# A change to a kernel

A Trainium2 kernel in raw Bass. Each change is traced through the code before it is run; then its result is given, and at the end why.

## The inputs

From the reference program:

~~~python
D_MODEL = 1024
BATCH = 1
SEQ = 512
DEPTH = 4
N_MIXERS = 3
D_FF = 4 * D_MODEL
Q_BLOCK = 128
ROPE_BASE = 10000.0
EPS = 1e-6
NEG_INF = -1e30
MLA_HEADS = 8
MLA_Q_RANK = 256
MLA_KV_RANK = 128
MLA_NOPE = 128
MLA_ROPE = 64
MLA_V = 128
SB_HEADS = 16
SB_HEAD_DIM = D_MODEL // SB_HEADS
RET_HEADS = 4
RET_KEY_DIM = D_MODEL // RET_HEADS
RET_VAL_DIM = 2 * D_MODEL // RET_HEADS
RET_CHUNK = 128
N_MLA_LAYERS = (DEPTH + 2) // 3
N_SB_LAYERS = (DEPTH + 1) // 3
N_RET_LAYERS = DEPTH // 3
DEPTH_2 = 1
HEAD_DIM = 64
ROPE_DIMS = HEAD_DIM // 4
ROPE_THETA = 500000.0
NORM_EPS = 1e-6
NEG_INF_2 = -1e30
NSA_HEADS = 8
NSA_KV_GROUPS = 2
NSA_Q_PER_KV = NSA_HEADS // NSA_KV_GROUPS
CMP_BLOCK = 32
CMP_STRIDE = 16
CMP_HIDDEN = 256
SLC_BLOCK = 64
SLC_TOPN = 16
FORCE_SCORE = 1e3
WIN = 512
NSA_QBLOCK = 64
DIL_PATTERNS = ((128, 1), (512, 4), (2048, 16))
DIL_GROUPS = len(DIL_PATTERNS)
DIL_HEADS_PER_GROUP = 4
DIL_WIDTH = DIL_HEADS_PER_GROUP * HEAD_DIM
DIL_BLOCK = 128
def setup_inputs(seed=0):
    out = dict(first_inputs(seed))
    for name, value in second_inputs(seed + 1).items():
        if name != "x":
            out[name + "_2"] = value
    return out
def setup_inputs(seed=0):
    import zlib
    import numpy as np
    out = dict(_drawn_inputs(seed))
    spreads = {}
    factors = {'mla_q_norm': 4.087,
     'ret_gn_g': 2.841,
     'norm1_g_2': 5.163,
     'nsa_q_norm_2': 8.0,
     'nsa_k_norm_2': 8.0,
     'cmp_pe_k_2': 8.0,
     'cmp_pe_v_2': 7.553,
     'dil_q_norm_2': 8.0,
     'dil_k_norm_2': 8.0,
     'norm2_g_2': 13.544}
    for name, (base, spread) in spreads.items():
        noise = np.random.default_rng([zlib.crc32(name.encode()), seed]).standard_normal(out[name].shape)
        drawn = base * np.exp(spread * noise) if base else spread * noise
        out[name] = __import__('jax').numpy.asarray(drawn.astype(out[name].dtype))
    for name, factor in factors.items():
        out[name] = (out[name] * factor).astype(out[name].dtype)
    return out
~~~

## The kernel

This version passes the check below. Parts that the changes do not touch are left out, as marked.

~~~python
from collections import Counter, namedtuple
from contextlib import ExitStack
import numpy as np
import concourse.bass as bass
from concourse import mybir
T = 512
D = 1024
P = 128
C = D // P
TB = T // P
FF = 4 * D
LAYERS = 4
# ... lines 13 to 19 left out
SB_H, SB_D = 16, 64
# ... lines 21 to 90 left out
STICK = (((0, 3, 0), (0, 1, P)), ((1, 3, 0), (1, 1, P)), ((0, 2, 0), (1, 2, 2 * P)), ((0, 0, 0),), ((1, 0, 0),))
PAIR = len(STICK)
Seg = namedtuple("Seg", "products keys mask values")
Row = namedtuple("Row", "segs gate ok group qb start stop dest out_lo out_n")
def build(nc, wstream, u_rows, v_rows, ada, ada_first, vecs, mats, phase, x_in, positions, out, stages):
# ... lines 96 to 99 left out
    with ctx:
# ... lines 101 to 169 left out
        s_hlow = sem("input_low")
# ... lines 171 to 233 left out
        s_logh = sem("log_high")
# ... lines 235 to 291 left out
        def nsa_pairs():
            pairs = []
            for j in range(4):
                for qb in range(TB):
                    q = slice(qb * P, qb * P + P)
                    n = (qb + 1) * P
                    for br in range(3):
                        pair = []
                        for g in range(NSA_G):
# ... lines 301 to 312 left out
                            pair.append(Row([seg], gates[:, qb, 3 * hd + br:3 * hd + br + 1], ok, j, qb,
                                            br == 0, br == 2, arena16[:, j] if qb == TB - 1 and br == 2 else None,
                                            64 * g, 64))
                        pairs.append(pair)
            return pairs
        def dil_pairs():
            pairs = []
            for c in range(2):
                for qb in range(TB):
                    q = slice(qb * P, qb * P + P)
                    n = (qb + 1) * P
                    pair = []
                    for odd in range(2):
# ... lines 326 to 332 left out
                        pair.append(Row(segs, None, None, 4 + c, qb, True, True,
                                        arena16[:, 8 + c] if qb == TB - 1 else None, 64 * odd, 64))
                    pairs.append(pair)
# ... lines 336 to 342 left out
        stick_soft = [y[:, 4 + i, :] for i in range(4)]
        stick_log16 = arena16[:, 28:28 + 2 * PAIR]
        stick_a = arena[:, 28 + 2 * PAIR:28 + 4 * PAIR, :]
# ... lines 346 to 348 left out
        stick_at = {(c, kb): (u, slice(at, at + T - kb * P)) for u, unit in enumerate(STICK) for c, kb, at in unit}
# ... lines 350 to 431 left out
            for k in range(C):
                if k == C - 2:
                    stream(0, 2)
                sp.dma_start(ada_early[:, k, :], ada_first[k]).then_inc(s_adae[k], 16)
            stream(2, RING)
            def late(c):
                if c >= 2:
                    sp.wait_ge(s_adas, EARLY_SUMS + c - 1)
                sp.dma_start(ada_late[:, c % 2, :], ada_first[C + c]).then_inc(s_adaw[c % 2], 16)
            at = 0
            for n, (kind, layer) in enumerate(stages):
                end = at + slots_of((kind, layer))
                if kind == "ffn" and layer < last_layer:
                    stream(at, at + 2)
                    stream_with_ada(at + 2, layer * ADA_GROUPS * C)
                    at += 2 + ADA_GROUPS * C
                elif kind in PHASE_WIDTHS:
                    if n:
                        stream(at, at + RING)
                    at += RING
                    if n:
                        sp.wait_ge(s_x, C * n)
                    lo = PHASE_OFFSET.get(kind, 0)
                    wide = sum(PHASE_WIDTHS[kind].values())
                    sp.dma_start(pc[:, lo:lo + wide], phase[kind]).then_inc(s_phase, 16)
                    if kind in ("mla", "ret"):
                        sp.dma_start(pc[:, 6 * T:7 * T].bitcast(i32), positions.to_broadcast([P, T]))\
                            .then_inc(s_phase, 16)
                if n == 0:
                    late(0)
                    late(1)
                    stream(at, at + 9)
                    at += 9
                    for c in range(2, 10):
                        late(c)
                    for c in range(10, 16):
                        if c in (10, 12, 14, 15):
                            stream(at, at + 1)
                            at += 1
                        late(c)
                stream(at, end, s_wlow if kind == "peer" else s_used)
                at = end
            sp.wait_ge(s_sparse, 1)
            for m in range(C):
                sp.wait_ge(s_x, C * (x_updates(stages) - 1) + m + 1)
                sp.dma_start(out[:, m, :], x[:, m, :]).then_inc(s_out, 16)
            sp.wait_ge(s_out, 16 * C)
        @block.gpsimd
        def _(pool):
            def weights_low(j, loops=0):
                pool.wait_ge(s_whigh, loops + (j + 1))
                nc.gpsimd.tensor_tensor(halves[:, j % RING, 1, :], ring[:, j % RING, :], halves[:, j % RING, 0, :],
                                        ALU.subtract).then_inc(s_wlow, 1)
            pool.dma_start(vec[:, :], vecs).then_inc(s_vec, 16)
            pool.dma_start(x[:, :, :], x_in).then_inc(s_const, 16)
            pool.dma_start(mat[:, :, :], mats).then_inc(s_const, 16)
            nc.gpsimd.memset(ones[:, :], 1.0).then_inc(s_ones, 1)
            nc.gpsimd.memset(epsb[:, :], EPS).then_inc(s_ones, 1)
            nc.gpsimd.memset(eps_weighted[:, :], EPS * W_SCALE ** 2).then_inc(s_ones, 1)
            nc.gpsimd.memset(ones16, 1.0).then_inc(s_ones, 1)
            def lows(lo, hi):
                whole = max(hi - lo, 0) // RING
                if whole:
                    with pool.Fori(0, whole) as i:
                        for j in range(RING):
                            weights_low(lo + j, i * RING)
                for n in range(lo + whole * RING, hi):
                    weights_low(n)
            done, end, updates = 0, 0, 0
            for n, stage in enumerate(stages):
                if n:
                    lows(done, end + AHEAD)
                squares = y if stage[0] == "peer" else h
                for k in (0, 2) if n not in GROWN else ():
                    pool.wait_ge(s_xsq, C * (n - len(GROWN) if n > 1 else n) + k + 2)
                    nc.gpsimd.tensor_tensor(squares[:, k, :], squares[:, k, :], squares[:, k + 1, :],
                                            ALU.add).then_inc(s_first_pairs, 1)
                if n == 0:
                    lows(0, AHEAD)
                done = max(done, end + AHEAD)
                if stage[0] == "sb":
                    lows(done, end + 24 + AHEAD)
                    done = end + 24 + AHEAD
                    for n in range(SB_H // 2 * PAIR):
                        pool.wait_ge(s_logh, n + 1)
                        pair = stick_log16[:, PAIR * (n // PAIR % 2) + n % PAIR]
                        nc.gpsimd.tensor_tensor(pair[:, 1], stick_soft[n % 4], pair[:, 0], ALU.subtract)\
                            .then_inc(s_logl, 1)
                end += slots_of(stage)
                if stage[0] in ("nsa", "peer"):
                    continue
                ahead = FIRST if n + 1 in GROWN else AHEAD
                lows(done, end + ahead)
# ... lines 525 to 530 stand in the diff
            lows(done, first + SPLIT_AHEAD)
            step = 0
            def gather(n):
                if n == 0:
                    pool.wait_ge(s_index, 1)
                if n == 1:
                    pool.wait_ge(s_chosen, TB)
                if n >= GATHERS:
                    pool.wait_ge(s_step, n - GATHERS + 1)
                if n < 2 * SPARSE:
                    table = u_rows if n < SPARSE else v_rows
                    index = bass.IndirectOffsetOnAxis(ap=column(free_u32, n % SPARSE), axis=0)
                    nc.gpsimd.indirect_dma_start(gathered[n % GATHERS], None, table, index)\
                        .then_inc(s_rows[n % GATHERS], 16)
            for n in range(GATHERS):
                gather(n)
            for stretch, count in enumerate(STEPS):
                slots = E2_PART - U1_FIRST if stretch == 0 else E2_PART
                part = (0, 1, None, 2, None, 3, None)[stretch]
                for s in range(slots):
                    if part is not None:
                        block_ = min((2 * s * BLOCKS + slots) // (2 * slots) + 2, BLOCKS)
                        pool.wait_ge(s_hot, 2 * (BLOCKS * part + block_))
                    if first + s + SPLIT_AHEAD < n_slots:
                        weights_low(first + s + SPLIT_AHEAD)
                    for _ in due(s, LAST_STEPS if stretch == 6 else slots, count) if s < LAST_STEPS or stretch < 6 else ():
                        gather(step + GATHERS)
                        step += 1
                first += slots
        @block.tensor
        def _(pe):
            seen = Counter()
            def bank():
                t = seen["tile"]
                if t >= LIN_BANKS:
                    pe.wait_ge(s_evac, t - LIN_BANKS + 1)
                seen["tile"] += 1
                return ps[:, t % LIN_BANKS, :]
            def slot():
                n = seen["slot"]
                pe.wait_ge(s_wlow, n + 1)
                seen["slot"] += 1
                return n % RING
            def wait(s, key, n=0):
                seen[key] += n
                if seen[key]:
                    pe.wait_ge(s, seen[key])
            def sum_squares(squares, stat=None, n=T):
                b = bank()
                for k, sq in enumerate(squares):
                    wait(s_sq, "sq", 1)
                    mm = nc.tensor.matmul(b[:, 0:n], ones[:, :] if stat is None else stat, sq,
                                          start=(k == 0), stop=(k == len(squares) - 1))
                mm.then_inc(s_tile, 1)
            def token_means(squares, place, first, last, done=s_mean):
                for tb in range(TB):
                    mm = nc.tensor.matmul(ps[:, place, tb:tb + 1], squares[:, tb * P:tb * P + P], ones[:, 0:1],
                                          start=(first and tb == 0), stop=last, skip_group_check=True)
                if last:
                    mm.then_inc(done, 1)
            def token_norms(place, inverse=mean_inv):
                seen["minv"] += 1
                pe.wait_ge(s_minv, seen["minv"])
                for tb in range(TB):
                    mm = nc.tensor.matmul(ps[:, place, tb * P:tb * P + P], inverse[:, tb:tb + 1].to_broadcast([P, P]),
                                          ident, start=True, stop=True)
                mm.then_inc(s_norms, 1)
            def input_means(squares, place):
                for k in range(0, C, 2):
                    if k < 4:
                        wait(s_first_pairs, "first_pairs", 1)
                    else:
                        wait(s_last_pairs, "last_pairs", 1)
                    token_means(squares[:, k, :], place, k == 0, k == C - 2)
            def input_norm(squares, places=IN_NORM):
                if seen["x"] // C in GROWN:
                    token_norms(places[1], next_inv)
                    return
                input_means(squares, places[0])
                token_norms(places[1])
# ... lines 611 to 637 left out
            def first_tiles():
                banks, places = [bank() for _ in range(begun_tiles())], [slot() for _ in range(begun_tiles())]
                for k in range(C):
                    wait(s_hlow, "hlow", 1)
# ... lines 642 to 813 left out
            def stick_breaking():
# ... lines 815 to 820 left out
                def logits(p, units, head=0):
                    for u in units:
                        n = PAIR * p + u
                        if n >= 6:
                            pe.wait_ge(s_stick, n - 5)
                    def score(u, c, kb, at):
                        half = slice(64 * c, 64 * c + 64)
                        nc.tensor.matmul(ps[:, (PAIR * p + u) % 6, at:at + T - kb * P],
                                         arena[half, 8 + p, kb * P:kb * P + P], arena[half, p, kb * P:T],
                                         start=(at == 0), stop=False, skip_group_check=True)
                    def fill(u, at):
                        return nc.tensor.matmul(ps[:, (PAIR * p + u) % 6, at:at + P], ident16, fill16, start=False,
# ... lines 833 to 847 left out
                def logs(p, c, kb):
                    unit, cols = stick_at[c, kb]
                    return [stick_log16[:, PAIR * (p % 2) + unit, i, cols] for i in range(2)]
                def suffix(p, u):
                    pe.wait_ge(s_logl, PAIR * p + max(u, 2) + 1)
                    b = ps[:, (PAIR * p + u) % 6, :]
# ... lines 854 to 860 left out
                def mixed(p):
                    pe.wait_ge(s_stick, PAIR * p + PAIR)
                    if p >= 2:
                        pe.wait_ge(s_o, p - 1 + seen["group"])
                    for kb in range(TB):
                        for c in range(2):
                            unit, cols = stick_at[c, kb]
                            mm = nc.tensor.matmul(ps[64 * c:64 * c + 64, 6 + p % 2, kb * P:T],
                                                  nat(kb)[:, (2 * p + c) * 64:(2 * p + c) * 64 + 64],
                                                  stick_a[:, PAIR * (p % 2) + unit, cols],
                                                  start=(kb == 0), stop=(kb == TB - 1), skip_group_check=True)
                    mm.then_inc(s_pv, 1)
                for p in range(SB_H // 2 + 1):
                    last = p == SB_H // 2
# ... lines 875 to 890 left out
                seen["group"] += SB_H // 2
# ... lines 892 to 928 left out
            def pair_rows(pairs, places, fill):
# ... lines 930 to 932 left out
                for i in range(n + lag + 1):
# ... lines 934 to 944 left out
                    if lag <= i < n + lag:
                        pair = pairs[i - lag]
                        at = 0
                        for s in range(len(pair[0].segs)):
                            for c, row in enumerate(pair):
# ... lines 950 to 960 left out
                            at += pair[0].segs[s].keys
                    fill(i, 1)
                    if i >= lag + 1:
                        pair = pairs[i - lag - 1]
                        group = pair[0].group
                        if pair[0].qb == 0 and pair[0].start and group >= 2:
                            pe.wait_ge(s_o, base_group + group - 1 - pairs[0][0].group)
                        seen["ptc"] += 2 * len(pair[0].segs)
                        pe.wait_ge(s_ptc, seen["ptc"])
                        todo = [(s, kb) for s, sg in enumerate(pair[0].segs) for kb in range(len(sg.values))]
                        for k, (s, kb) in enumerate(todo):
                            for c, row in enumerate(pair):
# ... lines 973 to 1237 left out
        def _(act):
# ... lines 1239 to 1458 left out
            def stick_breaking():
# ... lines 1460 to 1466 left out
                def softplus(p, u):
                    n = PAIR * p + u
# ... lines 1469 to 1474 left out
                def weights(p, u):
                    if u == 0 and p >= 2:
                        act.wait_ge(s_pv, seen["pv"] + p - 1)
                    act.wait_ge(s_suf, PAIR * p + u + 1)
                    nc.scalar.activation(stick_a[:, PAIR * (p % 2) + u, :], ps[:, (PAIR * p + u) % 6, :], ACT.Exp)\
                        .then_inc(s_stick, 1)
                for p in range(SB_H // 2 + 1):
                    last = p == SB_H // 2
# ... lines 1483 to 1488 left out
                    if not last:
                        for u in range(2, PAIR):
# ... lines 1491 to 1497 left out
                seen["pv"] += SB_H // 2
# ... lines 1499 to 1527 left out
            def pair_rows(pairs, places, between):
                lag, n = places.lag, len(pairs)
                base_row, base_pv, base_pt = seen["row"], seen["pv"], seen["pt"]
                for i in range(n + lag + 2):
# ... lines 1532 to 1540 left out
                    if lag <= i < n + lag:
                        pair = pairs[i - lag]
                        if 2 * (i - lag) >= len(places.turned):
                            act.wait_ge(s_pv, base_pv + i - lag - len(places.turned) // 2 + 1)
                        for s in range(len(pair[0].segs)):
                            for c, row in enumerate(pair):
# ... lines 1547 to 1750 left out
        def _(dve):
# ... lines 1752 to 1813 left out
            def halve(pair, src, done, last_done):
                nc.vector.tensor_copy(pair[:, 0], src).then_inc(done, 1)
                seen["vd"] += 1
                dve.wait_ge(done, seen["vd"])
                nc.vector.tensor_tensor(pair[:, 1], src, pair[:, 0], ALU.subtract).then_inc(last_done, 1)
            def head_low(r, gi):
                dve.wait_ge(s_oh, seen["group"] + 1)
                nc.vector.tensor_tensor(r.dest[:, 1], ps[r.out_lo:r.out_lo + r.out_n, 6 + gi % 2, :], r.dest[:, 0],
                                        ALU.subtract).then_inc(s_o, 1)
# ... lines 1823 to 1837 left out
            def split_grown(which, shift):
                normed, next_ = ps[:, OUT_NORM[1], :], ps[:, IN_NORM[1], :]
                dve.wait_ge(s_norms, seen["norms"] - 1)
                for k in range(C + 3):
# ... lines 1842 to 1852 left out
                    if k >= 3:
# ... lines 1854 to 1856 left out
                        if shift is None:
                            nc.vector.tensor_tensor(h16[:, j, 1], y[:, j, :], h16[:, j, 0], ALU.subtract)\
                                .then_inc(s_hlow, 1)
                        else:
                            nc.vector.scalar_tensor_tensor(out=h16[:, j, 1], in0=y[:, j, :],
                                                           scalar=mod[:, shift + j:shift + j + 1], in1=h16[:, j, 0],
                                                           op0=ALU.add, op1=ALU.subtract).then_inc(s_hlow, 1)
                seen["out"] += C
                seen["hhigh"] += C
                dve.wait_ge(s_hlow, seen["hhigh"])
# ... lines 1867 to 1871 left out
            def split_input(which, shift=None, place=IN_NORM[1], squares=h, begun=False):
# ... lines 1873 to 1882 left out
                for k in range(C + 1):
# ... lines 1884 to 1887 left out
                    if k:
# ... lines 1889 to 1891 left out
                        if shift is None:
                            nc.vector.tensor_tensor(h16[:, j, 1], y[:, j, :], h16[:, j, 0], ALU.subtract)\
                                .then_inc(s_hlow, 1)
                        else:
                            nc.vector.scalar_tensor_tensor(out=h16[:, j, 1], in0=y[:, j, :],
                                                           scalar=mod[:, shift + j:shift + j + 1], in1=h16[:, j, 0],
                                                           op0=ALU.add, op1=ALU.subtract).then_inc(s_hlow, 1)
                seen["hhigh"] += C
                dve.wait_ge(s_hlow, seen["hhigh"])
# ... lines 1901 to 2045 left out
            def mla():
# ... lines 2047 to 2057 left out
                for k in range(3):
# ... lines 2059 to 2061 left out
                    nc.vector.scalar_tensor_tensor(out=latent16[:, k, 1], in0=ps[:, (seen["tile"] + k) % LIN_BANKS, :],
                                                   scalar=latent_gains[k], in1=latent16[:, k, 0], op0=ALU.mult,
                                                   op1=ALU.subtract).then_inc(s_evac, 1)
# ... lines 2065 to 2098 left out
            def ffn(with_ada):
# ... lines 2100 to 2102 left out
                with dve.Fori(0, FF // P // 8) as i:
                    for j in range(8):
# ... lines 2105 to 2108 left out
                        nc.vector.tensor_tensor(chunk[:, 1, :], (rinv, tmp)[j % 2][:, :], chunk[:, 0, :],
                                                ALU.subtract).then_inc(s_hidl, 1)
# ... lines 2111 to 2116 left out
                if with_ada:
                    for n in range(ADA_PIECES):
# ... lines 2119 to 2121 left out
                        nc.vector.tensor_tensor(ada_low[:, piece], ada_sum[:, piece], ada_high[:, piece],
                                                ALU.subtract).then_inc(s_adal, 1)
# ... lines 2124 to 2145 left out
            def stick_breaking():
# ... lines 2147 to 2154 left out
                def clamped(p, u):
                    n = PAIR * p + u
                    dve.wait_ge(s_z, n + 1)
                    nc.vector.tensor_scalar(stick_e[n % 4], ps[:, n % 6, :], CLAMP, None, ALU.min).then_inc(s_zc, 1)
                def softplus(p, u):
                    n = PAIR * p + u
                    dve.wait_ge(s_sp, n + 1)
                    if u == 0 and p >= 2:
                        dve.wait_ge(s_suf, PAIR * (p - 1))
                    if n >= 4:
                        dve.wait_ge(s_logl, n - 3)
                    dst = stick_soft[n % 4]
                    link(nc.vector.tensor_tensor(dst, stick_e[n % 4], ps[:, n % 6, :], ALU.max))
                    nc.vector.tensor_copy(stick_log16[:, PAIR * (p % 2) + u, 0], dst).then_inc(s_logh, 1)
                for p in range(SB_H // 2 + 1):
                    last = p == SB_H // 2
                    if not last:
# ... lines 2172 to 2175 left out
                        for u in range(2, PAIR):
                            clamped(p, u)
                        for u in range(2, PAIR):
                            softplus(p, u)
                    if p:
                        dve.wait_ge(s_oh, seen["group"] + 1)
                        nc.vector.tensor_tensor(arena16[:, p - 1, 1], ps[:, 6 + (p - 1) % 2, :], arena16[:, p - 1, 0],
                                                ALU.subtract).then_inc(s_o, 1)
                        seen["group"] += 1
                output(1)
            def retention():
# ... lines 2187 to 2193 left out
                for hd in range(RET_H):
                    tiles(4)
                    for a in (16, 18):
# ... lines 2197 to 2202 left out
                        nc.vector.tensor_tensor(first, y[:, 4, :], y[:, 5, :], ALU.subtract).then_inc(s_rot, 1)
# ... lines 2204 to 2220 left out
            def pair_rows(pairs, places):
# ... lines 2222 to 2224 left out
                for i in range(n + lag + 3):
# ... lines 2226 to 2248 left out
                    if i >= lag + 3 and pairs[i - lag - 3][0].dest is not None:
                        row = pairs[i - lag - 3][0]
                        dve.wait_ge(s_oh, seen["group"] + 1)
                        nc.vector.tensor_tensor(row.dest[:, 1], ps[:, 5 + row.group % 2, :], row.dest[:, 0],
                                                ALU.subtract).then_inc(s_o, 1)
# ... lines 2254 to 2267 left out
            def nsa():
# ... lines 2269 to 2312 left out
                unit, ended, used = 0, marks["up_tl"], base + 54
                for m in range(8):
                    dve.wait_ge(s_sig, 2 * m + 2)
                    for depth, dst, weight in ((4, y[:, m, :], arena[:, 28 + m, :]),
                                               (2, arena[:, 44 + m % 4, :], arena[:, 36 + m, :])):
                        used += (unit + depth) // 8 - unit // 8
                        unit += depth
                        ended += int(unit % 8 > 0)
                        dve.wait_ge(s_used, used) if unit % 8 == 0 else dve.wait_ge(s_tile, ended)
# ... lines 2322 to 2342 left out
            def experts():
# ... lines 2344 to 2352 left out
                for hd in range(PEER_H):
# ... lines 2354 to 2370 left out
                    for i in range(4):
                        ins = nc.vector.tensor_tensor(of_heads(expert[2])[:, i], best_v[:, i],
                                                      best_v[:, i, :, 0:1].to_broadcast([P, TB, PEER_K]), ALU.subtract)
# ... lines 2374 to 2387 left out
                    link(nc.vector.tensor_tensor(digits16[:, 1], one(places_f[:, 0, :]), one(rows_f), ALU.subtract))
# ... lines 2389 to 2422 left out
                for tb in range(TB):
                    now = slice(tb * P, tb * P + P)
                    dve.wait_ge(s_chosen, tb + 1)
                    nc.vector.scalar_tensor_tensor(out=chosen[:, 3, now],
                                                   in0=ps[:, seen["tile"] % LIN_BANKS, 2 * P:3 * P],
                                                   scalar=G_SCALE, in1=chosen[:, 2, now], op0=ALU.mult,
                                                   op1=ALU.subtract).then_inc(s_evac, 1)
# ... lines 2430 to 2474 left out
                def low(j, part):
# ... lines 2476 to 2478 left out
                    pair = acts16[:, lo:lo + E2_PART, :, j, :]
                    nc.vector.tensor_tensor(pair[:, :, 1], gated[j % 2], pair[:, :, 0], ALU.subtract).then_inc(s_actl, 1)
# ... lines 2481 to 2740 left out
~~~

## The check

Each version is built for the chip and then run in the instruction-level simulator with its race detector on. The run must end, and the outputs must be finite and agree with the reference within bounds. A version can fail by a data race, a semaphore race, a deadlock, NaN or inf, wrong values, a read of memory that it has not written, or a refusal by the build. The simulator fills memory that was never written with NaN and refuses most reads of bytes that still belong to an earlier tile.

## Change 1, to the kernel above

~~~diff
--- before.py
+++ after.py
@@ -525,6 +525,8 @@
                 done = end + ahead
                 for k in range(C if n else POOL_ADDS):
                     pool.wait_ge(s_normed_out, C * updates + k + 1)
+                    if n and k >= 3:
+                        pool.wait_ge(s_hlow, C * (n + 1) + k - 2)
                     nc.gpsimd.tensor_tensor(x[:, k, :], x[:, k, :], y[:, k, :], ALU.add).then_inc(s_x, 1)
                 updates += 1
             first = n_slots - slots_of(stages[-1]) + 8 + E2_PART + U1_FIRST
~~~

### Trace

1. The diff has one hunk, in the Pool queue's residual loop. For stages n ≥ 1 and chunks k = 3..7 it puts `pool.wait_ge(s_hlow, C * (n + 1) + k - 2)` before the add into `x[:, k, :]`. No buffer, bank, shape or operand changes. The one newly waited semaphore is `s_hlow`.

2. Who increments `s_hlow`? The printed increments are the low halves `h16[:, j, 1]` in `split_grown` and `split_input`, all on the Vector queue, C = 8 per call. Each function then does `seen["hhigh"] += C` and `dve.wait_ge(s_hlow, seen["hhigh"])`, so the count equals 8 times the number of splits finished. No printed line clears it. Increments come from one strict-FIFO engine, so a larger target cannot be met by a different producer.

3. Numbers. At n = 1 the splits for stages 0 and 1 give 16. The new targets are 17 (k = 3), 18, 19, 20, 21 (k = 7). At n = 4 they are 41..45, and at n = 7 they are 65..69. Each target is the low half of chunk k - 3 for stage n + 1. The wait therefore asks that the next stage's split be already running while this stage's residual is being added.

4. Can that be so? With `split_input` it could not, if its norm needs the squares of the finished x: the Pool would hold x at k = 3 and the next split would never start. With `split_grown` it can: it reads `OUT_NORM[1]` and `IN_NORM[1]` together, runs `for k in range(C + 3)`, and under `if k >= 3` forms the low half, with the remaining chunks trailing to k = 10. The question becomes whether n + 1 is in `GROWN` for every n from 1 that reaches this loop.

5. The definition of `GROWN` is left out. Printed evidence: the Pool waits on `s_xsq` for `C * (n - len(GROWN) if n > 1 else n)` when n is not grown. Stage 1 having its own count of 8 fits `GROWN` starting at 2. Subtracting the whole length for any later non-grown stage means all grown stages precede it. `split_grown` also has a `shift is None` branch, as a stage without modulation would need, which points to nsa as grown. With four layers of mixer plus ffn as stages 0..7, nsa 8 and peer 9, a set 2..8 gives counts 0, 8 and 16 for stages 0, 1 and 9. The loop is skipped for nsa and peer by `continue`, so n = 1..7 need 2..8. The guard `if n` excludes stage 0, whose successor is ordinary.

6. Cycle inside the grown split? Low(j) needs x chunk j in the scaled `y[:, j, :]`. Trip k = 3: the Vector queue publishes normed output 3, then low 0, which needs x(0); the Pool added x(0) with no new wait. x(3) then waits for low 0. Trip k = 4: low 1 needs x(1), and x(4) waits for low 1. Trip k = 7: low 4 needs x(4), which needed low 1, and x(7) waits for low 4. Trips 8..10 form lows 5, 6, 7 from x(5), x(6), x(7), already released. The chain falls by three chunks each time, so it ends. The middle step at lines 1842 to 1852 is unseen; a wait for x(k) within trip k, ahead of low(k - 3), would close a cycle, while a lag of one or more would not.

7. Could the older wait hold back a low? `s_normed_out` for chunk k is due in trip k, and low(k - 3) follows it on the printed structure, so both become true in the same trip.

8. Pool neighbours: `lows(done, end + ahead)` is issued before the adds, so the weights for the next stage's opening tiles are out before the Pool stalls. PE's `first_tiles` waits on `s_hlow`, and the lows do not visibly wait on those tiles. SP's `wait_ge(s_x, C * n)` merely comes later.

9. Races: the edit removes no wait and adds no access. The Pool reads of `y[:, k, :]` keep their wait on `s_normed_out`. Delaying add k widens the time before `y[:, k, :]` is rescaled, and that rescaling must already wait for x(k), since it uses x.

10. Forecast: the new wait is met by the grown split of the next stage, three chunks behind. The riskiest point is the k = 3 wait at n = 1 for 17, closed by the low of chunk 0 under `if k >= 3`. The remaining danger is a deadlock, if some stage 2..8 is not grown or the unseen step waits for x(k).

Verdict before the run: it passes the check (chance of passing: 75 in 100).

### Result

The version deadlocked.

~~~text
DeadlockException: Deadlock detected!
simulate(): machine quiescent with 47 timeline(s) still parked — deadlock:
  core 0 I-1379: parked on SemWait { wait: SyncWait { sync_type: semaphore, id: 114, ant_name: Some("input_low"), wait_mode: sem_ge_imm, wait_value: Some(321), wait_reg: None }, receive_overhead_ns: 35 }
  core 0 I-25445: parked on SemWait { wait: SyncWait { sync_type: semaphore, id: 154, ant_name: Some("scaled"), wait_mode: sem_ge_imm, wait_value: Some(28), wait_reg: None }, receive_overhead_ns: 8 }
  core 0 I-32511: parked on SemWait { wait: SyncWait { sync_type: semaphore, id: 156, ant_name: Some("x_updated"), wait_mode: sem_ge_imm, wait_value: Some(20), wait_reg: None }, receive_overhead_ns: 7 }
  core 0 I-39260: parked on SemWait { wait: SyncWait { sync_type: semaphore, id: 104, ant_name: Some("slot_used"), wait_mode: sem_ge_reg, wait_value: None, wait_reg: Some("SP_tmp_465") }, receive_overhead_ns: 0 }
[cut]
~~~

## Trying a fix

The first parked line waits for `input_low` to reach 321, far above the trace's largest target of 69. In the new Pool wait, 321 is `C * (n + 1) + k - 2` with n = 39, k = 3. The sb branch's `for n in range(SB_H // 2 * PAIR)` counts 8 * 5 trips and leaves the enclosing `n` at 39. Only k = 0..2 of stage 2 are then added: `x_updated` stands at 16 + 3 = 19, so another line waits for 20. The list is cut. The added wait needs the stage number, which `updates` still holds: it grows once per residual, and nsa and peer, which skip it, come last. Renaming the loop variable would also change the `n` that `ahead` reads; that line stays.

~~~diff
--- before.py
+++ after.py
@@ -527,5 +527,5 @@
                     pool.wait_ge(s_normed_out, C * updates + k + 1)
                     if n and k >= 3:
-                        pool.wait_ge(s_hlow, C * (n + 1) + k - 2)
+                        pool.wait_ge(s_hlow, C * (updates + 1) + k - 2)
                     nc.gpsimd.tensor_tensor(x[:, k, :], x[:, k, :], y[:, k, :], ALU.add).then_inc(s_x, 1)
                 updates += 1
~~~

Stage 2 now waits for 25 to 29, and the other stages keep their targets. Stage 1 has the same targets as before and the run got past it, which speaks for a grown split that trails by three chunks. `if n` stays right, as 39 is true like 2. The remaining risk is a later stage, chiefly the one before nsa, whose successor does not split in this way; a second deadlock would then show. Chance of passing: 88 in 100.

The patched version passed the check.

The run confirms that `updates` supplies the stage number, so the fault is cured and the change kept; the patched version was not run on a chip. That nsa and peer "come last" rests on left-out lines. The forecast's "does not split in this way" is unsupported: the stage before nsa passed with the wait. `ahead = FIRST if n + 1 in GROWN` still reads the rebound `n` and could be mended.

## Why change 1 failed

A Python `for` loop binds its variable in the enclosing function, and the name keeps its last value when the loop ends; the rule comes from the language in which the builder is written, not from the hardware. Before the change, the residual loop asked only whether `n` was nonzero, and its wait on `s_normed_out` counted with `updates`. A chip would hang too, because the built program holds the immediate 321 and its own x updates sit behind that wait.

The trace in hindsight. Step 3 went wrong in its general claim, that each target is the low half of chunk k - 3 for stage n + 1. It evaluated `C * (n + 1) + k - 2` for n = 1, 4 and 7, where the numbers are right, and assumed that `n` was still the stage at that line in every stage. In the sb stage it is 39. No step visited the rebinding in the `if stage[0] == "sb":` block, which is printed in the same loop body.

The passing kernel tolerated the rebinding. `C if n` needs only a nonzero value, and `enumerate` sets `n` again on the next stage. The other later use, `ahead = FIRST if n + 1 in GROWN else AHEAD`, only chooses how far the weight splits run ahead.

Step 4's "every n from 1" repeats the assumption, and so do step 5's "n = 1..7 need 2..8", step 6's claim that the chain ends, as far as it covers stage 2, and the closing in step 10. Step 8's remark that SP's wait "merely comes later" also fails: with x held at 19 in stage 2, SP's waits for the later stages are never met. The risk named in step 10, the wait for 17 at n = 1, was not the failure: the run got past stage 1. The lag argument of step 6 agrees with the pass of the patched version.

To carry over. When a change adds an expression that reads a loop variable, such as the target of a wait, check every rebinding of that name between the loop head and the new line, and evaluate the expression on the branch that rebinds it.
